# A change to a kernel

A Trainium2 kernel in raw Bass. Each change is traced through the code before it is run; then its result is given, and at the end why.

## The inputs

From the reference program:

~~~python
D_MODEL = 1024
BATCH = 1
SEQ = 256
DEPTH = 1
RNN_WIDTH = 1024
RNN_BLOCKS = 16
RNN_BLOCK_DIM = RNN_WIDTH // RNN_BLOCKS
CONV_WIDTH = 4
LRU_C = 8.0
N_HEADS = 8
HEAD_DIM = 128
ATTN_WIDTH = N_HEADS * HEAD_DIM
ROPE_DIM = HEAD_DIM // 4
ROPE_THETA = 500000.0
MOBA_BLOCK = 256
MOBA_TOPK = 3
Q_CHUNK = 256
N_EXPERTS = 32
TOP_K = 4
D_EXPERT = 1024
SWIGLU_LIMIT = 7.0
SWIGLU_ALPHA = 1.702
EXPERT_ROWS = 256
EPS = 1e-6
NEG = -1e30
kernel_name = 'hybrid_rglru_moba_moe'
_drawn_inputs = setup_inputs
def setup_inputs(seed: int = 0) -> dict:
    key = jax.random.key(seed)
    ks = jax.random.split(key, 21)
    f32 = jnp.float32
    def nrm(k, shape, scale):
        return jax.random.normal(k, shape, f32) * scale
    in_cols = 2 * RNN_WIDTH + 3 * ATTN_WIDTH + 2 * D_MODEL
    u = jax.random.uniform(ks[9], (DEPTH, RNN_WIDTH), f32, minval=0.9, maxval=0.999)
    s_lam = u ** (1.0 / LRU_C)
    return {
        'x': nrm(ks[0], (BATCH, SEQ, D_MODEL), 1.0),
        'norm_mix_g': 1.0 + nrm(ks[1], (DEPTH, D_MODEL), 0.02),
        'w_in': nrm(ks[2], (DEPTH, D_MODEL, in_cols), D_MODEL ** -0.5),
        'conv_w': nrm(ks[3], (DEPTH, CONV_WIDTH, RNN_WIDTH), CONV_WIDTH ** -0.5),
        'conv_b': nrm(ks[4], (DEPTH, RNN_WIDTH), 0.01),
        'lru_wx': nrm(ks[5], (DEPTH, RNN_BLOCKS, RNN_BLOCK_DIM, RNN_BLOCK_DIM), RNN_BLOCK_DIM ** -0.5),
        'lru_bx': nrm(ks[6], (DEPTH, RNN_WIDTH), 0.01),
        'lru_wa': nrm(ks[7], (DEPTH, RNN_BLOCKS, RNN_BLOCK_DIM, RNN_BLOCK_DIM), RNN_BLOCK_DIM ** -0.5),
        'lru_ba': nrm(ks[8], (DEPTH, RNN_WIDTH), 0.01),
        'lru_a_param': jnp.log(s_lam) - jnp.log1p(-s_lam),
        'w_proj_rnn': nrm(ks[10], (DEPTH, RNN_WIDTH, D_MODEL), RNN_WIDTH ** -0.5),
        'w_proj_attn': nrm(ks[11], (DEPTH, ATTN_WIDTH, D_MODEL), ATTN_WIDTH ** -0.5),
        'w_out': nrm(ks[12], (DEPTH, D_MODEL, D_MODEL), D_MODEL ** -0.5),
        'norm_ffn_g': 1.0 + nrm(ks[13], (DEPTH, D_MODEL), 0.02),
        'router_w': nrm(ks[14], (DEPTH, D_MODEL, N_EXPERTS), D_MODEL ** -0.5),
        'router_b': nrm(ks[15], (DEPTH, N_EXPERTS), 0.01),
        'expert_w_gu': nrm(ks[16], (DEPTH, N_EXPERTS, D_MODEL, 2 * D_EXPERT), D_MODEL ** -0.5),
        'expert_b_gu': nrm(ks[17], (DEPTH, N_EXPERTS, 2 * D_EXPERT), 0.01),
        'expert_w_down': nrm(ks[18], (DEPTH, N_EXPERTS, D_EXPERT, D_MODEL), D_EXPERT ** -0.5),
        'expert_b_down': nrm(ks[19], (DEPTH, N_EXPERTS, D_MODEL), 0.01),
        'norm_final_g': 1.0 + nrm(ks[20], (D_MODEL,), 0.02),
    }
def setup_inputs(seed=0):
    import zlib
    import numpy as np
    out = dict(_drawn_inputs(seed))
    spreads = {}
    factors = {'lru_bx': 21.683,
     'lru_ba': 34.255,
     'expert_b_gu': 8.0,
     'expert_b_down': 8.0,
     'norm_final_g': 8.727,
     'router_b': 2.706}
    for name, (base, spread) in spreads.items():
        noise = np.random.default_rng([zlib.crc32(name.encode()), seed]).standard_normal(out[name].shape)
        drawn = base * np.exp(spread * noise) if base else spread * noise
        out[name] = __import__('jax').numpy.asarray(drawn.astype(out[name].dtype))
    for name, factor in factors.items():
        out[name] = (out[name] * factor).astype(out[name].dtype)
    return out
~~~

## The kernel

This version passes the check below. Parts that the changes do not touch are left out, as marked.

~~~python
from contextlib import ExitStack
import numpy as np
import concourse.bass as bass
from concourse import mybir
D = 1024
T = 256
P = 128
KT = D // P
TT = T // P
H = 8
N_E = 32
TOP_K = 4
SLOTS = 64
# ... lines 14 to 16 left out
EPS = 1e-6
NEG = -1e30
ROPE = 32
# ... lines 20 to 28 left out
PIECES = 4
LOW, HIGH = -3.0e38, 3.0e38
V_GMIX, V_CONVW, V_CONVB, V_BX, V_BA, V_AP, V_GFFN, V_GROW, N_VEC = 0, 1, 5, 6, 7, 8, 9, 10, 11
GU_RUN = 4
DN_RUN = 4
def program(nc, x, vecs, rope, w_in, lru_wx, lru_wa, w_proj_rnn, w_proj_attn, w_out,
            router_w, router_b, w_gu, b_gu, w_down, b_down, norm_final_g, out):
    f32, f32r, bf16, i32 = mybir.dt.float32, mybir.dt.float32r, mybir.dt.bfloat16, mybir.dt.int32
    ALU, ACT, AX = mybir.AluOpType, mybir.ActivationFunctionType, mybir.AxisListType
# ... lines 38 to 40 left out
    with ctx:
        def sb(name, shape, dt=f32):
            return ctx.enter_context(nc.sbuf_tensor(name, shape, dt))
        def sem(name):
            return ctx.enter_context(nc.semaphore(name))
# ... lines 46 to 48 left out
        def at(name, kb, shape, dt=f32):
            return nc.alloc_sbuf_tensor_at(name, shape, dt, offset=slab0 + int(kb * KB))
        land = [at(f"land{i}", 16 * i, [P, KT, 512]) for i in range(LAND)]
        w_hi = at("w_hi", 32, [P, PIECES, KT, P], f32r)
        w_lo = at("w_lo", 48, [P, PIECES, KT, P], f32r)
        w_hi_rows = at("w_hi_rows", 32, [P, PIECES, 2, 512], f32r)
        w_lo_rows = at("w_lo_rows", 48, [P, PIECES, 2, 512], f32r)
# ... lines 56 to 71 left out
        mix_hi, mix_lo = at("mix_hi", 168, [P, KT, T], f32r), at("mix_lo", 176, [P, KT, T], f32r)
        x1T, hn = at("x1T", 184, [P, KT, T]), at("hn", 168, [P, TT, D])
# ... lines 74 to 76 left out
        sq_out = at("sq_out", 192, [P, TT, D], bf16)
        x_sb = at("x_sb", 160, [P, TT, D])
        gu = [[at(f"gu{par}_{m}", 96 * par + 32 * m, [P, GU_RUN, 2 * D]) for m in range(2)] for par in range(2)]
        dn = [at(f"dn{h}", 64 + 16 * h, [P, DN_RUN, D]) for h in range(2)]
        gfin = at("gfin", 160, [P, D])
        actT = at("actT", 164, [P, 4, P])
        y_sb = at("y_sb", 166, [P, 512])
        g1, l1, act_s = (at(n, 168 + 2 * i, [P, 512]) for i, n in enumerate(("g1", "l1", "act_s")))
        wT = [at(f"wT{i}", 174 + i, [P, T]) for i in range(2)]
        xg = at("xg", 176, [P, 512])
        sel_g = [at(f"sel_g{i}", 178 + i, [P, TT, P]) for i in range(2)]
        sel = [at(f"sel{i}", 180 + i / 4, [P, TT, SLOTS], bf16) for i in range(2)]
        bsel = [at(f"bsel{i}", 180.5 + i / 4, [P, SLOTS]) for i in range(2)]
        dn_last = [at(f"dn_last{h}", 16 * h, [P, DN_RUN, D]) for h in range(2)]
        actT_last, y_last = at("actT_last", 176, [P, 4, P]), at("y_last", 170, [P, 512])
        y_hold = at("y_hold", 168, [P, 4, HALF])
        squares = at("squares", 184, [P, TT, D], bf16)
        fin = at("fin", 188, [P, TT, D])
        part = [at(f"part{i}", 184 + 4 * i, [P, TT, D], bf16) for i in range(3)]
        b4 = at("b4", 196, [P, HALF])
        bdn4, gT4 = at("bdn4", 200, [P, HALF]), at("gT4", 202, [P, T])
        sel0 = at("sel0", 203.25, [P, TT, SLOTS])
        lg, rep = at("lg", 181, [P, TT, 36]), at("rep", 181.5, [P, TT, 36])
        mask, ex = at("mask", 182, [P, TT, N_E]), at("ex", 182.25, [P, TT, N_E])
        m8, v8 = at("m8", 182.5, [P, TT, 8]), at("v8", 182.5625, [P, TT, 8])
        maskb = at("maskb", 182.625, [P, TT, N_E], bf16)
        gates4 = at("gates4", 182.75, [P, TT, 4, N_E])
        zrow = at("zrow", 203, [1, P], bf16)
        gates, pos = sb("gates", [P, TT, N_E + 1]), sb("pos", [P, TT, N_E + 1])
        vec = sb("vec", [P, N_VEC, KT])
        rw = sb("rw", [P, KT, N_E])
        rbb = sb("rbb", [P, N_E])
        ident = sb("ident", [P, P])
        tri = sb("tri", [P, P], bf16)
        ones = sb("ones", [P, P], bf16)
        iota = sb("iota", [P, SLOTS])
        ident4 = sb("ident4", [P, N_E + 1])
        stat = sb("stat", [P, 72])
        ss, rstd = stat[:, 0:2], stat[:, 2:4]
        ss2, rstd2 = stat[:, 4:6], stat[:, 6:8]
        ss3, rstd3 = stat[:, 8:10], stat[:, 10:12]
        negm, gsum, rsum = stat[:, 12:14], stat[:, 14:16], stat[:, 16:18]
# ... lines 119 to 124 left out
        spu = stat[:, 48:56]
        sp2 = stat[:, 56:64]
        ss2p = stat[:, 64:68].rearrange("p (t n) -> p t n", t=TT)
        cnt_i = sb("cnt_i", [1, 1], i32)
        ps = ctx.enter_context(nc.psum_tensor("ps", [P, 8, 512], f32))
        hn_rows = hn[:, :, :].rearrange("q t (k p) -> q t k p", k=KT)
        x_rows = x_sb[:, :, :].rearrange("q t (p k) -> q t k p", k=KT)
        def by_rows(t):
            return t.rearrange("q (j p) -> q j p", j=DN_RUN)
# ... lines 134 to 140 stand in the diff
        gu_landed = [[sem(f"gu_landed{p}_{m}") for m in range(2)] for p in range(2)]
        early_landed = [[sem(f"early_landed{p}_{m}") for m in range(4)] for p in range(2)]
        dn_landed = [sem(f"dn_landed{h}") for h in range(2)]
        (vec_landed, rope_landed, wx_landed, wa_landed, b4_landed, rw_landed, rbb_landed,
         bdn_landed, gfin_landed, out_landed) = (sem(n + "_landed") for n in (
             "vec", "rope", "wx", "wa", "b4", "rw", "rbb", "bdn", "gfin", "out"))
        rot_landed = [sem("rotq_landed"), sem("rotk_landed")]
        consts_ready, bd_zeroed, pool_step = sem("consts_ready"), sem("bd_zeroed"), sem("pool_step")
        iota_ready, zrow_ready = sem("iota_ready"), sem("zrow_ready")
        bias_ready, dve_step = sem("bias_ready"), sem("dve_step")
        ss_ready, var_ready, sd_ready, xs_ready = (sem(n) for n in ("ss_ready", "var_ready", "sd_ready", "xs_ready"))
        xT_filled, xT_ready = sem("xT_filled"), sem("xT_ready")
        xT_hi = sem("xT_hi")
        ss1_ready, xs1_ready = sem("ss1_ready"), sem("xs1_ready")
        absap_ready, expap_ready, cc_ready = sem("absap_ready"), sem("expap_ready"), sem("cc_ready")
        xc_ready, rope_done = sem("xc_ready"), sem("rope_done")
        gates_filled, gates_read, tanh_done, a_ready = (sem(n) for n in (
            "gates_filled", "gates_read", "tanh_done", "a_ready"))
        zsig_ready, sxc_ready, a2_ready, m2_ready, mult_ready, gelu_ready, hg_ready, hghi_ready, hglo_ready = (
            sem(n) for n in ("zsig_ready", "sxc_ready", "a2_ready", "m2_ready", "mult_ready", "gelu_ready",
                             "hg_ready", "hghi_ready", "hglo_ready"))
        s_filled, negmax_ready, p_exp, p_ready = (sem(n) for n in (
            "s_filled", "negmax_ready", "p_exp", "p_ready"))
        pT_filled, pT_ready, o_filled, ohi_ready, o_ready = (sem(n) for n in (
            "pT_filled", "pT_ready", "o_filled", "ohi_ready", "o_ready"))
        mixr_done, mixsum_ready, mixT_filled, mixhi_ready, mix_ready = (sem(n) for n in (
            "mixr_done", "mixsum_ready", "mixT_filled", "mixhi_ready", "mix_ready"))
        first_half = sem("first_half")
        x1_ready, ss2_ready, var2_ready, sd2_ready, rstd2_ready, hn_ready = (sem(n) for n in (
            "x1_ready", "ss2_ready", "var2_ready", "sd2_ready", "rstd2_ready", "hn_ready"))
        x1T_filled, x1T_ready, x1T_last, rw_scaled, sel0_ready = (sem(n) for n in (
            "x1T_filled", "x1T_ready", "x1T_last", "rw_scaled", "sel0_ready"))
        part0_ready, rest_ready, part1_ready, parts_ready = (sem(n) for n in (
            "part0_ready", "rest_ready", "part1_ready", "parts_ready"))
        lg_filled, negm_ready, ex_ready, mask_ready, pos_filled, pos_ready = (sem(n) for n in (
            "lg_filled", "negm_ready", "ex_ready", "mask_ready", "pos_filled", "pos_ready"))
        gates_ready, count_ready, gT_filled, gT_ready, y_opened = (sem(n) for n in (
            "gates_ready", "count_ready", "gT_filled", "gT_ready", "y_opened"))
        sel_ready, gathered, xg_ready = sem("sel_ready"), sem("gathered"), sem("xg_ready")
        gu_used, dn_used, gu_read = sem("gu_used"), sem("dn_used"), sem("gu_read")
        wT_filled, wT_ready, glu_ready, sig_ready, t_ready, act_ready = (sem(n) for n in (
            "wT_filled", "wT_ready", "glu_ready", "sig_ready", "t_ready", "act_ready"))
        actT_filled, actT_ready, y_ready = sem("actT_filled"), sem("actT_ready"), sem("y_ready")
        added, held = sem("added"), sem("held")
        last_landed = [sem(f"last_landed{i}") for i in range(4)]
        moe_done, ss3_ready, sd3_ready, fin_ready = (sem(n) for n in (
# ... lines 187 to 189 left out
        def most_rows(eng):
            eng.wait_ge(count_ready, 1)
# ... lines 192 to 210 left out
        def _(sp):
            for t in range(TT):
                sp.dma_start(x_sb[:, t, :], x[0, t * P:(t + 1) * P, :]).then_inc(x_landed[t], 16)
# ... lines 214 to 324 left out
        def _(pool):
            steps = [0]
            def link(ins):
                steps[0] += 1
                ins.then_inc(pool_step, 1)
                pool.wait_ge(pool_step, steps[0])
# ... lines 331 to 346 left out
            for q in range(4):
                ins = pool.affine_select(out=ident4[:, :], in_=ident4[:, :], compare_op=ALU.not_equal, fill=1.0,
# ... lines 349 to 357 left out
        def _(pe):
            mm = nc.tensor.matmul
# ... lines 360 to 387 left out
            def by_rows_of(h, bank, src_hi, src_lo, mixing=False, between=None):
                for c in range(2):
                    q = 2 * h + c
                    p = q % PIECES
                    ks = (2 * p, 2 * p + 1)
# ... lines 393 to 396 left out
                    def times_hi(t, src):
                        rows = slice(t * P, (t + 1) * P)
# ... lines 399 to 401 left out
                    def times_lo(t):
                        rows = slice(t * P, (t + 1) * P)
# ... lines 404 to 416 left out
                    elif end:
                        for t in range(TT):
# ... lines 419 to 423 left out
                            if t == 0 and h >= 32:
                                last.then_inc(first_half, 1)
                    else:
# ... lines 427 to 429 left out
                        pe.wait_ge(lo_ready, q + 1)
# ... lines 431 to 434 left out
                last.then_inc(filled, 1)
            def lru_gates(j):
# ... lines 437 to 444 left out
                mm(ps[:, b, T:2 * T], wa_bd[:, j, :], xc[:, j, :], start=True, stop=True).then_inc(gates_filled, 1)
# ... lines 446 to 451 left out
            def scores(i):
# ... lines 453 to 459 left out
                mm(ps[:, 4 + i % 2, P:384], q[:, P:T], k, start=True, stop=True).then_inc(s_filled, 1)
# ... lines 461 to 468 left out
            def times_v(i):
# ... lines 470 to 478 left out
                mm(o[:, P:T], v1, pT[i % 2][:, T:384], start=False, stop=True).then_inc(o_filled, 1)
            for h in range(16, 20):
# ... lines 481 to 485 left out
                by_rows_of(h, h // 2 % 2 * 2, x_hi, x_lo)
            for i in range(H):
# ... lines 488 to 490 left out
                by_rows_of(h, h // 2 % 2 * 2, x_hi, x_lo)
# ... lines 492 to 497 left out
            for h in range(28, 32):
                if h % 2 == 0:
                    pe.wait_ge(evicted, h + 2)
                by_rows_of(h, h // 2 % 2 * 2, hg_hi, hg_lo)
                if h == 28:
                    times_v(H - 1)
            def turn_mix(b):
                pe.wait_ge(mixr_done, 4)
                pe.wait_ge(mixsum_ready, 2 * b + 2)
                for j in (2 * b, 2 * b + 1):
                    for c in range(2):
                        for t in range(TT):
                            last = nc.tensor.transpose(ps[:, j, c * T + t * P:c * T + (t + 1) * P],
                                                       z_ga[:, t, (2 * j + c) * P:(2 * j + c + 1) * P], ident[:, :])
                    last.then_inc(mixT_filled, 1)
            pe.wait_ge(o_ready, H)
            for h in range(32, 36):
                by_rows_of(h, 4 + h // 2 % 2 * 2, o_hi, o_lo)
# ... lines 516 to 559 stand in the diff
            mm(ps[:, 7, 64:96], ones[:, :], maskb[:, 0, :], start=True, stop=False)
            mm(ps[:, 7, 64:96], ones[:, :], maskb[:, 1, :], start=False, stop=True).then_inc(pos_filled, 1)
            keep_clock(3, 3)
            def gather(buf, bank=6):
                for k in range(KT):
                    for n, (t, q) in enumerate((t, q) for t in range(TT) for q in range(3)):
# ... lines 566 to 584 stand in the diff
                    last = nc.tensor.transpose(ps[:, 7, t * P:(t + 1) * P], gates4[:, t], ident[:, :])
                last.then_inc(gT_filled, 1)
                pe.wait_ge(gT_ready, 1)
                pe.wait_ge(bdn_landed, 64)
                for q in range(4):
                    t, rows = q // 2, slice(32 * q, 32 * q + 32)
                    mm(ps[:, q, :], gT4[rows, t * P:(t + 1) * P], bdn4[rows, :], start=False, stop=False)
            def combine(par, t, y=y_sb, stop=False):
                for h in range(2):
                    last = mm(ps[:, 2 * t + h, :], wT[par][64 * h:64 * h + 64, t * P:(t + 1) * P],
# ... lines 595 to 615 stand in the diff
                        for c in range(2):
                            for h in range(2):
                                last = mm(ps[64 * h:64 * h + 64, 4 + c, :], xg[:, k * SLOTS:(k + 1) * SLOTS],
# ... lines 619 to 624 stand in the diff
                for t in range(TT):
                    last = nc.tensor.transpose(ps[:, bank, t * P:(t + 1) * P], sel_g[par][:, t, :], ident[:, :])
                last.then_inc(wT_filled, 1)
            def turn_act(E, par):
                pe.wait_ge(act_ready, E + (par + 1))
                for j in range(4):
                    last = nc.tensor.transpose(ps[:, 7, j * P:(j + 1) * P], act_s[:, j * P:(j + 1) * P], ident[:, :])
                last.then_inc(actT_filled, 1)
            def down(half, bank=6, src=actT, js=range(DN_RUN), dn=dn):
                for j in js:
                    for h in range(2):
                        last = mm(ps[64 * h:64 * h + 64, bank, :], src[:, j, half * SLOTS:(half + 1) * SLOTS],
                                  dn[half][:, j, h * HALF:(h + 1) * HALF],
                                  start=half == 0 and j == 0, stop=half == 1 and j == DN_RUN - 1)
                return last
            def expert(E, X, par, meanwhile=None, first=False, at_once=False, early=0):
                up(E, X, par, first, early, at_once)
                turn_weights(X, par)
                pe.wait_ge(sel_ready, X + (par + 2))
                if not first:
# ... lines 645 to 649 left out
                elif at_once:
                    keep_clock(7, 5)
                if not (first or at_once):
                    combine(1 - par, 0)
                turn_act(E, par)
                if first or at_once:
# ... lines 656 to 659 left out
                pe.wait_ge(xg_ready, X + (par + 2))
                for half in range(2):
                    pe.wait_ge(dn_landed[half], 16 * E + 16 * (par + 1) - 16 * at_once)
                    down(half).then_inc(dn_used, 1)
# ... lines 664 to 667 left out
            def step(E, par, first=False):
# ... lines 669 to 673 left out
                if not first:
                    for half in range(2):
                        pe.wait_ge(dn_landed[half], 16 * (E + par))
                        down(half).then_inc(dn_used, 1)
                pe.wait_ge(gu_read, E + (par + 2))
                turn_weights(E, par, 5)
                pe.wait_ge(xg_ready, E + (par + 2))
# ... lines 681 to 684 left out
            def last_step():
# ... lines 686 to 691 left out
                pe.wait_ge(gu_read, e + 2)
# ... lines 693 to 740 left out
        def _(act):
# ... lines 742 to 785 left out
            for k in range(KT):
                if k % 2 == 0:
                    act.wait_ge(xT_filled, k // 2 + 1)
                A(x_hi[:, k, :], ps[:, 4 + k // 2, (k % 2) * T:(k % 2 + 1) * T], ACT.Copy,
                  scale=vec[:, V_GMIX, k:k + 1]).then_inc(xT_hi, 1)
# ... lines 791 to 799 left out
            def swap_rope(i, z):
                act.wait_ge(evicted, 4 + 12 + 4 * i)
                for half in range(2):
                    act.dma_start(rot[i][16 * half:16 * half + 16, :, :],
                                  z[16 * (1 - half):16 * (1 - half) + 16, :, :]).then_inc(rot_landed[i], 16)
# ... lines 805 to 813 left out
            for h in range(9, 11):
                turn(h)
                for j in range(4 * (h - 9), 4 * (h - 9) + 4):
                    A(th[:, j, :], sa[:, j, :], ACT.Tanh, scale=cpos[:, j:j + 1]).then_inc(tanh_done, 1)
            act.wait_ge(tanh_done, KT)
            for h in range(11, 13):
# ... lines 820 to 822 left out
                for j in range(4 * (h - 11), 4 * (h - 11) + 4):
                    A(sa[:, j, :], sa[:, j, :], ACT.Exp, scale=cneg[:, j:j + 1]).then_inc(a_ready, 1)
# ... lines 825 to 830 left out
            A(th[:, :, :], th[:, :, :], ACT.Sqrt).then_inc(mult_ready, 1)
# ... lines 832 to 846 left out
            def keep_pT(i):
# ... lines 848 to 850 left out
                A(pT[i % 2][:, :], ps[:, 6, 0:384], ACT.Copy).then_inc(pT_ready, 1)
            def keep_o(i):
                act.wait_ge(o_filled, i + 1)
                A(o_hi[:, i, :], ps[:, 7, 0:T], ACT.Copy).then_inc(ohi_ready, 1)
            exps(0)
            for i in range(1, H + 1):
# ... lines 857 to 862 left out
                if i == 1:
                    act.wait_ge(hg_ready, 1)
                    A(hg_hi[:, :, :], z_gate[:, :, :], ACT.Copy).then_inc(hghi_ready, 1)
# ... lines 866 to 870 left out
            def keep_mix(j):
                act.wait_ge(mixT_filled, j + 1)
                A(mix_hi[:, 2 * j:2 * j + 2, :], ps[:, j, :].rearrange("p (c t) -> p c t", c=2),
                  ACT.Copy).then_inc(mixhi_ready, 1)
# ... lines 875 to 883 left out
            def square(n, t, columns):
                A(sq_out[:, t, columns], x_sb[:, t, columns], ACT.Square,
                  accum_out=ss2p[:, t, n:n + 1]).then_inc(ss2_ready, 1)
            def keep_x1T(n):
                act.wait_ge(x1T_filled, n + 1)
                A(x1T[:, 2 * n:2 * n + 2, :], ps[:, n, :].rearrange("p (c t) -> p c t", c=2),
                  ACT.Copy).then_inc(x1T_ready, 1)
            A(spare, spare, ACT.Sqrt)
            for t in range(TT):
                act.wait_ge(x1_ready, t + 1)
# ... lines 894 to 906 stand in the diff
                A(ex[:, t, :], lg[:, t, 0:N_E], ACT.Exp, bias=negm[:, t:t + 1]).then_inc(ex_ready, 1)
            act.wait_ge(hn_ready, TT)
            for t in range(TT):
                A(part[0][:, t, :], hn[:, t, :], ACT.Copy).then_inc(part0_ready, 1)
            for t in range(TT):
                act.wait_ge(rest_ready, t + 1)
                A(part[1][:, t, :], hn[:, t, :], ACT.Copy).then_inc(part1_ready, 1)
            A(spare, spare, ACT.Sigmoid)
            def expert(E, par, meanwhile=None):
                act.wait_ge(wT_filled, E + (par + 1))
                A(wT[par][:, :], ps[:, 7, 0:T], ACT.Copy).then_inc(wT_ready, 1)
                act.wait_ge(glu_ready, E + (par + 1))
                A(act_s[:, :], g1[:, :], ACT.Sigmoid, scale=ALPHA).then_inc(sig_ready, 1)
# ... lines 920 to 922 left out
                A(y_sb[:, :], ps[:, 6, :], ACT.Copy).then_inc(y_ready, 1)
            def keep_gates():
                act.wait_ge(gT_filled, 1)
                A(gT4[:, :], ps[:, 7, 0:T], ACT.Copy).then_inc(gT_ready, 1)
# ... lines 927 to 932 left out
            def step(E, par, first=False):
                act.wait_ge(glu_ready, E + (par + 1))
                A(act_s[:, :], g1[:, :], ACT.Sigmoid, scale=ALPHA).then_inc(sig_ready, 1)
                if not first:
                    act.wait_ge(dn_used, 2 * E + 2 * par)
                    A(y_sb[:, :], ps[:, 6, :], ACT.Copy).then_inc(y_ready, 1)
                act.wait_ge(wT_filled, E + (par + 1))
                A(wT[par][:, :], ps[:, 5, 0:T], ACT.Copy).then_inc(wT_ready, 1)
            step(STEPS, 0, first=True)
# ... lines 942 to 948 left out
            A(act_s[:, :], g1[:, :], ACT.Sigmoid, scale=ALPHA).then_inc(sig_ready, 1)
            act.wait_ge(wT_filled, E + 2)
            A(wT[1][:, :], ps[:, 5, 0:T], ACT.Copy).then_inc(wT_ready, 1)
            act.wait_ge(dn_used, 2 * (E + 1))
            A(y_sb[:, :], ps[:, 6, :], ACT.Copy).then_inc(y_ready, 1)
            act.wait_ge(dn_used, 2 * (E + 2))
            A(y_last[:, :], ps[:, 4, :], ACT.Copy).then_inc(y_ready, 1)
# ... lines 956 to 962 left out
            for t in range(TT):
# ... lines 964 to 967 left out
                A(rstd3[:, t:t + 1], ss3[:, t:t + 1], ACT.Sqrt, scale=1.0 / D, bias=eps).then_inc(sd3_ready, 1)
# ... lines 969 to 971 left out
        def _(dve):
            V = nc.vector
            steps = [0]
            def link(ins):
                steps[0] += 1
                ins.then_inc(dve_step, 1)
                dve.wait_ge(dve_step, steps[0])
            def rsqrt_mean(total, r, t, summed, var):
                dve.wait_ge(summed, t + 1)
                V.tensor_scalar(r[:, t:t + 1], total[:, t:t + 1], 1.0 / D, EPS, ALU.mult, ALU.add).then_inc(var, 1)
# ... lines 982 to 991 left out
            V.reciprocal(rstd, rstd).then_inc(var_ready, 1)
            dve.wait_ge(var_ready, 1)
            V.tensor_scalar(xs[:, 0, :], x_sb[:, 0, :], rstd[:, 0:1], None, ALU.mult).then_inc(xs_ready, 1)
# ... lines 995 to 998 left out
            def split_lo(q):
                dve.wait_ge(hi_ready, q + 1)
# ... lines 1001 to 1024 left out
            def conv(j):
# ... lines 1026 to 1032 left out
                for back in (1, 2, 3):
                    ins = V.scalar_tensor_tensor(out=xc[:, j, back:T], in0=z[:, 0:T - back],
# ... lines 1035 to 1056 left out
            def scan(js):
                for j in js:
                    ins = V.tensor_tensor_scan(out=xc[:, j, :], data0=sa[:, j, :], data1=sx[:, j, :], initial=0.0,
# ... lines 1060 to 1143 left out
            def bank(b):
                return ps[:, b, :].rearrange("p (c t) -> p c t", c=2)
            dve.wait_ge(zsig_ready, 1)
            for b in range(2):
                split_both(30 + 2 * b)
                split_both(31 + 2 * b)
                dve.wait_ge(filled, 28 + 2 * b + 2)
# ... lines 1151 to 1153 left out
            def add_attention(b):
                for t in range(TT):
                    if t == 0:
                        dve.wait_ge(first_half, b + 1)
                    else:
                        dve.wait_ge(filled, 32 + 2 * b + 2)
                    z = z_ga[:, t, 512 * b:512 * b + 512]
                    link(V.tensor_tensor(z, z, ps[:, 4 + 2 * b + t, :], ALU.mult))
                    V.tensor_tensor(z, z, z_gr[:, t, 512 * b:512 * b + 512], ALU.add).then_inc(mixsum_ready, 1)
            def leave_mix(j):
                dve.wait_ge(mixhi_ready, j + 1)
                V.tensor_tensor(mix_lo[:, 2 * j:2 * j + 2, :], bank(j), mix_hi[:, 2 * j:2 * j + 2, :].bitcast(f32),
                                ALU.subtract).then_inc(mix_ready, 1)
# ... lines 1167 to 1173 left out
            split_both(36)
            add_attention(1)
            split_lo(2 * 37)
            leave_mix(2)
            leave_mix(3)
            split_lo(2 * 37 + 1)
            split_both(38)
            dve.wait_ge(filled, 38)
            for t in range(TT):
# ... lines 1183 to 1225 stand in the diff
                                   scalar=1.0, in1=mask[:, :, :], op0=ALU.add, op1=ALU.mult).then_inc(pos_ready, 1)
            dve.wait_ge(pos_ready, 1)
            dve.wait_ge(iota_ready, 1)
            for t in range(TT):
                ins = V.tensor_scalar(sel0[:, t, :], iota[:, :], pos[:, t, 0:1], None, ALU.is_equal)
# ... lines 1231 to 1247 stand in the diff
                                          iota[:, :].unsqueeze(1).to_broadcast([P, 2, SLOTS]),
                                          pos[:, t, ds(e, 1)], gates[:, t, ds(e, 1)], ALU.is_equal, ALU.mult)
                ins.then_inc(sel_ready, 1)
            def build(e, buf):
                V.tensor_copy(bsel[buf][:, :], ident4[:, ds(e, 1)].to_broadcast([P, SLOTS]))
                for t in range(TT):
                    V.tensor_scalar(sel[buf][:, t, :], iota[:, :], pos[:, t, ds(e, 1)], None, ALU.is_equal)
                weigh(buf, e)
            V.memset(stat[:, 30:31], 0.0).then_inc(gu_read, 1)
            def take_tokens(bank=6):
                V.tensor_tensor(xg[:, :].rearrange("p (k s) -> p k s", k=KT),
# ... lines 1259 to 1273 stand in the diff
            for t in range(TT):
                dve.wait_ge(part1_ready, t + 1)
                V.tensor_tensor(part[2][:, t, :], hn[:, t, :], part[1][:, t, :], ALU.subtract).then_inc(parts_ready, 1)
            dve.wait_ge(parts_ready, TT)
            def activation(E, par):
                dve.wait_ge(gu_used, 4 * E + 4 * (par + 1))
                V.tensor_scalar(by_rows(g1[:, :]), by_columns(ps[:, 4, :]), LIMIT, None, ALU.min).then_inc(glu_ready, 1)
                V.tensor_scalar(by_rows(l1[:, :]), by_columns(ps[:, 5, :]), LIMIT, -LIMIT, ALU.min, ALU.max).then_inc(gu_read, 1)
                dve.wait_ge(gu_read, E + (par + 2))
                V.scalar_tensor_tensor(out=l1[:, :], in0=l1[:, :], scalar=1.0, in1=g1[:, :], op0=ALU.add, op1=ALU.mult).then_inc(
# ... lines 1284 to 1290 left out
            def expert(E, X, e, par, bank=6):
                build(e + (par + 1), 1 - par)
                activation(E, par)
                dve.wait_ge(gathered, X + (par + 2))
                take_tokens(bank)
# ... lines 1296 to 1309 left out
            def again(p):
                dve.wait_ge(moe_done, TT)
                V.tensor_copy(y_hold[:, :, :], ps[:, 0:4, :]).then_inc(held, 1)
                V.tensor_scalar(pos[:, :, :], pos[:, :, :], -float(SLOTS), None, ALU.add).then_inc(pos_ready, 1)
                dve.wait_ge(pos_ready, p + 1)
                build(0, 0)
                dve.wait_ge(gathered, PER_PASS * p)
# ... lines 1317 to 1332 left out
def kernel(**inputs):
# ... lines 1334 to 1336 left out
    rows = [a["norm_mix_g"][0], *a["conv_w"][0], a["conv_b"][0], a["lru_bx"][0], a["lru_ba"][0], a["lru_a_param"][0],
            a["norm_ffn_g"][0], a["norm_ffn_g"][0].reshape(P, KT).T.reshape(D)]
    vecs = np.ascontiguousarray(np.stack(rows).reshape(N_VEC, KT, P).transpose(2, 0, 1).reshape(P, N_VEC * KT))
    half = ROPE // 2
# ... lines 1341 to 1359 left out
~~~

## The check

Each version is built for the chip and then run in the instruction-level simulator with its race detector on. The run must end, and the outputs must be finite and agree with the reference within bounds. A version can fail by a data race, a semaphore race, a deadlock, NaN or inf, wrong values, a read of memory that it has not written, or a refusal by the build. The simulator fills memory that was never written with NaN and refuses most reads of bytes that still belong to an earlier tile. The race detector takes semaphore waits and drains, with what follows from them, as order. Queue order serves between TensorE's matmuls and transposes, except in the row-tile case below; on another engine it does not order a compute instruction's write after an earlier compute instruction's read, whatever the distance. It also counts as data races, when nothing orders them, two engines on one PSUM bank and 32-partition quadrant, reads included; two matmuls from different row tiles of one tiling mode into one bank and quadrant; and two Pool instructions in which different Q7 cores both read or both write the same 16 partitions, the cores being counted from each operand's start partition. A wait on an engine's compute instruction covers its earlier compute instructions. Most reads of SBUF or PSUM bytes last written under another tensor's name are refused, padding included.

## Change 1, to the kernel above

~~~diff
--- before.py
+++ after.py
@@ -134,7 +134,7 @@
         def by_columns(t):
             return t.rearrange("q (p j) -> q j p", j=DN_RUN)
         x_landed = [sem(f"x_landed{t}") for t in range(TT)]
-        gathered_half, xg_half = sem("gathered_half"), sem("xg_half")
+        gathered_part, xg_part = sem("gathered_part"), sem("xg_part")
         first_landed, spare_ready = [sem(f"first_landed{i}") for i in range(2)], sem("spare_ready")
         w_landed = [sem(f"w_landed{i}") for i in range(LAND)]
         hi_ready, lo_ready, filled, evicted = sem("hi_ready"), sem("lo_ready"), sem("filled"), sem("evicted")
@@ -516,44 +516,76 @@
                 if h == 34:
                     turn_mix(0)
             def transpose_x1(n):
-                pe.wait_ge(x1_ready, n // 2 * 2 + 2)
+                pe.wait_ge(x1_ready, 2)
                 for c in range(2):
                     for t in range(TT):
                         last = nc.tensor.transpose(ps[:, n, c * T + t * P:c * T + (t + 1) * P],
                                                    x_sb[:, t, (2 * n + c) * P:(2 * n + c + 1) * P], ident[:, :])
                 last.then_inc(x1T_filled, 1)
-            def logits(n):
-                if n < 3:
-                    pe.wait_ge(x1T_ready, max(n + 1, TT))
-                else:
-                    pe.wait_ge(x1T_last, 1)
+            def transpose_rest(t):
+                pe.wait_ge(x1_ready, 2 + t + 1)
+                for c in range(4):
+                    last = nc.tensor.transpose(ps[:, 2 + t, c * P:(c + 1) * P],
+                                               x_sb[:, t, (4 + c) * P:(5 + c) * P], ident[:, :])
+                last.then_inc(x1T_filled, 1)
+            def logits(t, ks):
+                for k in ks:
+                    last = mm(ps[:, t, 0:N_E], x1T[:, k, t * P:(t + 1) * P], rw[:, k, :],
+                              start=k == 0, stop=k == KT - 1)
+                return last
+            def last_block():
                 for t in range(TT):
-                    for k in (2 * n, 2 * n + 1):
-                        last = mm(ps[:, t, 0:N_E], x1T[:, k, t * P:(t + 1) * P], rw[:, k, :],
-                                  start=n == 0 and k == 0, stop=n == 3 and k == KT - 1)
-                if n == 3:
-                    last.then_inc(lg_filled, 1)
-            def turn_first_x1():
-                transpose_x1(0)
-                transpose_x1(1)
+                    rows = slice(t * P, (t + 1) * P)
+                    for p in range(PIECES):
+                        q = 2 * 38 + p
+                        if t == 0:
+                            pe.wait_ge(hi_ready, q + 1)
+                        for k in (2 * p, 2 * p + 1):
+                            mm(ps[:, 6 + t, :], mix_hi[:, k, rows], w_hi_rows[:, p, k % 2, :], start=k == 0, stop=False)
+                            mm(ps[:, 6 + t, :], mix_lo[:, k, rows], w_hi_rows[:, p, k % 2, :], start=False, stop=False)
+                        if t == 0:
+                            pe.wait_ge(lo_ready, q + 1)
+                        for k in (2 * p, 2 * p + 1):
+                            last = mm(ps[:, 6 + t, :], mix_hi[:, k, rows], w_lo_rows[:, p, k % 2, :],
+                                      start=False, stop=k == KT - 1)
+                        if (t, p) == (0, 2):
+                            transpose_x1(0)
+                            transpose_x1(1)
+                        if (t, p) == (0, 3):
+                            last.then_inc(first_half, 1)
+                        if (t, p) == (1, 0):
+                            transpose_rest(0)
+                        if (t, p) == (1, 1):
+                            pe.wait_ge(rw_scaled, 1)
+                            pe.wait_ge(x1T_ready, 2)
+                            for half in range(TT):
+                                logits(half, range(4))
+                        if (t, p) == (1, 2):
+                            pe.wait_ge(x1T_ready, 3)
+                            logits(0, range(4, KT)).then_inc(lg_filled, 1)
+                last.then_inc(filled, 2)
             by_rows_of(36, 4, mix_hi, mix_lo, mixing=True, between=lambda: turn_mix(1))
             by_rows_of(37, 4, mix_hi, mix_lo, mixing=True)
-            by_rows_of(38, 6, mix_hi, mix_lo, between=turn_first_x1)
-            pe.wait_ge(rw_scaled, 1)
-            by_rows_of(39, 6, mix_hi, mix_lo, between=lambda: logits(0))
-            logits(1)
-            transpose_x1(2)
-            transpose_x1(3)
-            logits(2)
+            last_block()
+            transpose_rest(1)
             def open_y(t):
                 for h in range(2):
                     last = mm(ps[:, 2 * t + h, :], ident[:, :], x_sb[:, t, h * HALF:(h + 1) * HALF],
                               start=True, stop=False)
                 last.then_inc(y_opened, 1)
-            logits(3)
+            def add_bias(par):
+                for c in range(2):
+                    for h in range(2):
+                        rows = slice(32 * (2 * c + h), 32 * (2 * c + h) + 32)
+                        mm(ps[64 * h:64 * h + 64, 4 + c, :], bsel[par][rows, :], b4[rows, :], start=True, stop=False)
+            pe.wait_ge(bias_ready, 2)
+            pe.wait_ge(b4_landed, 64)
+            add_bias(0)
+            pe.wait_ge(x1T_last, 1)
+            logits(1, range(4, KT)).then_inc(lg_filled, 1)
             pe.wait_ge(zrow_ready, 1)
             keep_clock(3, 5)
-            pe.wait_ge(mask_ready, 1)
+            pe.wait_ge(mask_ready, TT)
             mm(ps[:, 7, 0:N_E], tri[:, :], maskb[:, 0, :], start=True, stop=True)
             mm(ps[:, 7, N_E:2 * N_E], ones[:, :], maskb[:, 0, :], start=True, stop=False)
             mm(ps[:, 7, N_E:2 * N_E], tri[:, :], maskb[:, 1, :], start=False, stop=True)
@@ -566,19 +598,20 @@
                         last = mm(ps[:, bank, k * SLOTS:(k + 1) * SLOTS], part[q][:, t, k * P:(k + 1) * P],
                                   sel[buf][:, t, :], start=n == 0, stop=n == 3 * TT - 1)
                 last.then_inc(gathered, 1)
+            def gather_first(q):
+                if q == 1:
+                    pe.wait_ge(count_ready, 1)
+                if q >= 2:
+                    pe.wait_ge(xg_part, q - 1)
+                for j in range(2):
+                    for t in range(TT):
+                        last = mm(ps[:, 6 + q % 2, j * SLOTS:(j + 1) * SLOTS], hn[:, t, (2 * q + j) * P:(2 * q + j + 1) * P],
+                                  sel0[:, t, :], start=t == 0, stop=t == TT - 1)
+                last.then_inc(gathered if q == 3 else gathered_part, 1)
             pe.wait_ge(sel0_ready, 1)
             pe.wait_ge(hn_ready, TT)
-            for half in range(2):
-                if half == 1:
-                    pe.wait_ge(count_ready, 1)
-                for j in range(4):
-                    k = 4 * half + j
-                    for t in range(TT):
-                        last = mm(ps[:, 6 + half, j * SLOTS:(j + 1) * SLOTS], hn[:, t, k * P:(k + 1) * P],
-                                  sel0[:, t, :], start=t == 0, stop=t == TT - 1)
-                last.then_inc((gathered_half, gathered)[half], 1)
-            pe.wait_ge(bias_ready, 2)
-            pe.wait_ge(b4_landed, 64)
+            gather_first(0)
+            gather_first(1)
             def add_b_down():
                 pe.wait_ge(gates_ready, 1)
                 for t in range(TT):
@@ -595,21 +628,18 @@
                               y[64 * h:64 * h + 64, :], start=False, stop=stop)
                 return last
             def up(E, X, par, first=False, early=0, over=False):
-                if first:
-                    pe.wait_ge(xg_half, 1)
-                else:
+                if not first:
                     pe.wait_ge(xg_ready, X + (par + 1))
-                pe.wait_ge(gu_read, E + (par + 1))
-                for c in range(2):
-                    for h in range(2):
-                        rows = slice(32 * (2 * c + h), 32 * (2 * c + h) + 32)
-                        mm(ps[64 * h:64 * h + 64, 4 + c, :], bsel[par][rows, :], b4[rows, :], start=True, stop=False)
+                    pe.wait_ge(gu_read, E + (par + 1))
+                    add_bias(par)
                 for m in range(4):
                     if early:
                         pe.wait_ge(early_landed[par][m], 16 * early)
                     elif m % 2 == 0:
                         pe.wait_ge(gu_landed[par][m // 2], 8 * E - 16 - 16 * (over and par))
-                    if first and m == 2:
+                    if first and m < 3:
+                        pe.wait_ge(xg_part, m + 1)
+                    elif first:
                         pe.wait_ge(xg_ready, 1)
                     for r in range(2):
                         k = 2 * m + r
@@ -619,6 +649,9 @@
                                           gu[par][m // 2][:, m % 2 * 2 + r, c * D + h * HALF:c * D + (h + 1) * HALF],
                                           start=False, stop=k == KT - 1)
                     last.then_inc(gu_used, 1)
+                    if first and m == 0:
+                        gather_first(2)
+                        gather_first(3)
             def turn_weights(X, par, bank=7):
                 pe.wait_ge(parts_ready, TT)
                 pe.wait_ge(sel_ready, X + (par + 1))
@@ -894,13 +927,17 @@
                 square(0, t, slice(0, 512))
             keep_x1T(0)
             keep_x1T(1)
-            for t in range(TT):
-                act.wait_ge(x1_ready, TT + t + 1)
-                square(1, t, slice(512, 1024))
-            keep_x1T(2)
+            act.wait_ge(x1_ready, 3)
+            square(1, 0, slice(512, 1024))
+            act.wait_ge(x1T_filled, 3)
+            A(x1T[:, 4:8, 0:P], ps[:, 2, :].rearrange("p (c t) -> p c t", c=4), ACT.Copy).then_inc(x1T_ready, 1)
             act.wait_ge(var2_ready, 1)
-            A(rstd2, rstd2, ACT.Sqrt).then_inc(sd2_ready, 1)
-            act.wait_ge(rstd2_ready, 1)
+            A(rstd2[:, 0:1], rstd2[:, 0:1], ACT.Sqrt).then_inc(sd2_ready, 1)
+            act.wait_ge(x1_ready, 4)
+            square(1, 1, slice(512, 1024))
+            act.wait_ge(var2_ready, 2)
+            A(rstd2[:, 1:2], rstd2[:, 1:2], ACT.Sqrt).then_inc(sd2_ready, 1)
+            act.wait_ge(rstd2_ready, 2)
             A(hn_rows[:, 1], x_rows[:, 1], ACT.Copy, scale=rstd2[:, 1:2]).then_inc(hn_ready, 1)
             act.wait_ge(negm_ready, 1)
             for t in range(TT):
@@ -1183,43 +1220,44 @@
                 half = x_sb[:, t, 0:512]
                 V.tensor_tensor(half, half, ps[:, 4 + t, :], ALU.add).then_inc(x1_ready, 1)
             split_both(39)
-            for t in range(TT):
-                if t == 0:
-                    dve.wait_ge(first_half, 3)
-                else:
-                    dve.wait_ge(filled, 40)
+            def add_last(t):
                 half = x_sb[:, t, 512:1024]
                 V.tensor_tensor(half, half, ps[:, 6 + t, :], ALU.add).then_inc(x1_ready, 1)
-            dve.wait_ge(mix_ready, 4)
-            dve.wait_ge(filled, 40)
+            def mean_square(t, squares):
+                dve.wait_ge(ss2_ready, squares)
+                link(V.tensor_tensor(ss2[:, t:t + 1], ss2p[:, t, 0:1], ss2p[:, t, 1:2], ALU.add))
+                V.tensor_scalar(rstd2[:, t:t + 1], ss2[:, t:t + 1], 1.0 / D, EPS, ALU.mult, ALU.add).then_inc(var2_ready, 1)
+            def root(t):
+                dve.wait_ge(sd2_ready, t + 1)
+                V.reciprocal(rstd2[:, t:t + 1], rstd2[:, t:t + 1]).then_inc(rstd2_ready, 1)
+                dve.wait_ge(rstd2_ready, t + 1)
+            def choose(t):
+                dve.wait_ge(lg_filled, t + 1)
+                link(V.scalar_tensor_tensor(out=lg[:, t, 0:N_E], in0=ps[:, t, 0:N_E], scalar=rstd2[:, t:t + 1],
+                                            in1=rbb[:, :], op0=ALU.mult, op1=ALU.add))
+                link(V.max(m8[:, t, :], lg[:, t, 0:N_E]))
+                link(V.tensor_copy(v8[:, t, 0:TOP_K], m8[:, t, 0:TOP_K]))
+                link(V.match_replace(rep[:, t, :], v8[:, t, :], lg[:, t, :], HIGH))
+                V.tensor_scalar(maskb[:, t, :], rep[:, t, 0:N_E], HIGH, None, ALU.is_equal).then_inc(mask_ready, 1)
             V.memset(lg[:, :, N_E:36], LOW)
             V.memset(v8[:, :, TOP_K:8], LOW)
             dve.wait_ge(iota_ready, 1)
             V.tensor_copy(bsel[0][:, :], ident4[:, 0:1].to_broadcast([P, SLOTS])).then_inc(bias_ready, 1)
+            dve.wait_ge(first_half, 3)
+            add_last(0)
+            mean_square(0, 3)
+            root(0)
+            V.tensor_scalar(hn_rows[:, 0], x_rows[:, 0], rstd2[:, 0:1], None, ALU.mult).then_inc(hn_ready, 1)
+            dve.wait_ge(rbb_landed, 16)
+            choose(0)
+            dve.wait_ge(filled, 40)
+            add_last(1)
             dve.wait_ge(x1T_filled, 4)
-            V.tensor_copy(x1T[:, 6:8, :], bank(3)).then_inc(x1T_last, 1)
-            dve.wait_ge(ss2_ready, 2 * TT)
-            link(V.reduce_sum(ss2, ss2p, AX.X))
-            V.tensor_scalar(rstd2, ss2, 1.0 / D, EPS, ALU.mult, ALU.add).then_inc(var2_ready, 1)
-            dve.wait_ge(sd2_ready, 1)
-            V.reciprocal(rstd2, rstd2).then_inc(rstd2_ready, 1)
-            dve.wait_ge(rstd2_ready, 1)
-            V.tensor_scalar(hn_rows[:, 0], x_rows[:, 0], rstd2[:, 0:1], None, ALU.mult).then_inc(hn_ready, 1)
-            dve.wait_ge(lg_filled, 1)
-            dve.wait_ge(rbb_landed, 16)
-            for t in range(TT):
-                ins = V.scalar_tensor_tensor(out=lg[:, t, 0:N_E], in0=ps[:, t, 0:N_E],
-                                             scalar=rstd2[:, t:t + 1], in1=rbb[:, :], op0=ALU.mult, op1=ALU.add)
-            link(ins)
-            for t in range(TT):
-                ins = V.max(m8[:, t, :], lg[:, t, 0:N_E])
-            link(ins)
+            V.tensor_copy(x1T[:, 4:8, P:T], ps[:, 3, :].rearrange("p (c t) -> p c t", c=4)).then_inc(x1T_last, 1)
+            mean_square(1, 4)
+            root(1)
+            choose(1)
             V.tensor_scalar(negm, m8[:, :, 0], -1.0, None, ALU.mult).then_inc(negm_ready, 1)
-            link(V.tensor_copy(v8[:, :, 0:TOP_K], m8[:, :, 0:TOP_K]))
-            for t in range(TT):
-                ins = V.match_replace(rep[:, t, :], v8[:, t, :], lg[:, t, :], HIGH)
-            link(ins)
-            V.tensor_scalar(maskb[:, :, :], rep[:, :, 0:N_E], HIGH, None, ALU.is_equal).then_inc(mask_ready, 1)
             link(V.tensor_scalar(mask[:, :, :], rep[:, :, 0:N_E], HIGH, None, ALU.is_equal))
             dve.wait_ge(pos_filled, 1)
             V.scalar_tensor_tensor(out=pos[:, :, 0:N_E], in0=ps[:, 7, 0:2 * N_E].rearrange("p (t e) -> p t e", t=TT),
@@ -1231,17 +1269,18 @@
             ins.then_inc(sel0_ready, 1)
             link(V.reduce_max(cmax, ps[0:1, 7, 64:96], AX.X))
             V.tensor_copy(cnt_i[:, :], cmax).then_inc(count_ready, 1)
-            dve.wait_ge(ex_ready, TT)
-            link(V.tensor_tensor(ex[:, :, :], ex[:, :, :], mask[:, :, :], ALU.mult))
-            for t in range(TT):
-                ins = V.reduce_sum(gsum[:, t:t + 1], ex[:, t, :], AX.X)
-            link(ins)
-            link(V.reciprocal(rsum, gsum))
-            for t in range(TT):
-                V.tensor_scalar(gates[:, t, 0:N_E], ex[:, t, :], rsum[:, t:t + 1], None, ALU.mult)
-                ins = V.tensor_scalar(gates4[:, t], ex[:, t, :].unsqueeze(1).to_broadcast([P, 4, N_E]),
-                                      rsum[:, t:t + 1], None, ALU.mult)
-            ins.then_inc(gates_ready, 1)
+            def gate_weights():
+                dve.wait_ge(ex_ready, TT)
+                link(V.tensor_tensor(ex[:, :, :], ex[:, :, :], mask[:, :, :], ALU.mult))
+                for t in range(TT):
+                    ins = V.reduce_sum(gsum[:, t:t + 1], ex[:, t, :], AX.X)
+                link(ins)
+                link(V.reciprocal(rsum, gsum))
+                for t in range(TT):
+                    V.tensor_scalar(gates[:, t, 0:N_E], ex[:, t, :], rsum[:, t:t + 1], None, ALU.mult)
+                    ins = V.tensor_scalar(gates4[:, t], ex[:, t, :].unsqueeze(1).to_broadcast([P, 4, N_E]),
+                                          rsum[:, t:t + 1], None, ALU.mult)
+                ins.then_inc(gates_ready, 1)
             def weigh(buf, e):
                 for t in range(TT):
                     ins = V.tensor_scalar(sel_g[buf][:, t, :].rearrange("p (d s) -> p d s", d=2),
@@ -1259,15 +1298,22 @@
                                 ps[:, bank, :].rearrange("p (k s) -> p k s", k=KT),
                                 vec[:, V_GROW, :].unsqueeze(2).to_broadcast([P, KT, SLOTS]), ALU.mult).then_inc(
                     xg_ready, 1)
-            for half in range(2):
-                dve.wait_ge((gathered_half, gathered)[half], 1)
-                V.tensor_tensor(xg[:, half * 256:(half + 1) * 256].rearrange("p (k s) -> p k s", k=4),
-                                ps[:, 6 + half, 0:256].rearrange("p (k s) -> p k s", k=4),
-                                vec[:, V_GROW, 4 * half:4 * half + 4].unsqueeze(2).to_broadcast([P, 4, SLOTS]),
-                                ALU.mult).then_inc((xg_half, xg_ready)[half], 1)
-                if half == 0:
-                    dve.wait_ge(gates_ready, 1)
-                    weigh(0, 0)
+            def take_first(q):
+                if q < 3:
+                    dve.wait_ge(gathered_part, q + 1)
+                else:
+                    dve.wait_ge(gathered, 1)
+                V.tensor_tensor(xg[:, q * P:(q + 1) * P].rearrange("p (k s) -> p k s", k=2),
+                                ps[:, 6 + q % 2, 0:P].rearrange("p (k s) -> p k s", k=2),
+                                vec[:, V_GROW, 2 * q:2 * q + 2].unsqueeze(2).to_broadcast([P, 2, SLOTS]),
+                                ALU.mult).then_inc(xg_ready if q == 3 else xg_part, 1)
+            take_first(0)
+            take_first(1)
+            gate_weights()
+            dve.wait_ge(gates_ready, 1)
+            take_first(2)
+            take_first(3)
+            weigh(0, 0)
             for t in range(TT):
                 dve.wait_ge(part0_ready, t + 1)
                 V.tensor_tensor(hn[:, t, :], hn[:, t, :], part[0][:, t, :], ALU.subtract).then_inc(rest_ready, 1)
~~~

### Trace

1. Hunks in order.
- 134: `gathered_half`, `xg_half` become `gathered_part`, `xg_part`.
- 516: `transpose_x1` waits `x1_ready` 2. `transpose_rest`, `logits(t, ks)`, `last_block` and `add_bias` are new. Blocks 38 and 39 merge, token tile 0 first. Banks 0 to 7 and semaphores `first_half`, `filled`, `x1T_filled`, `lg_filled` are touched.
- 566: `gather_first(q)`, banks 6 and 7, four quarters.
- 595 and 619: `up` with `first` waits on quarters, and quarters 2 and 3 are gathered after m == 0.
- 894: ACT squares and roots per token tile, and copies half of `x1T` from bank 2.
- 1183: DVE does the last add, mean square, root and top-k per tile. The memsets of `lg` and `v8` and the copy into `bsel[0]` now come before the wait on `filled` 40. `mix_ready` 4 is no longer waited there.
- 1231 and 1259: `gate_weights` is a function, and `take_first` works by quarters.

2. Indices of `last_block`. `q = 2 * 38 + p` gives 76, 77, 78, 79 for p = 0..3. The old blocks gave q = 76, 77 (h = 38) and 78, 79 (h = 39), with `p = q % PIECES` = 0..3, so the weight slots match. k covers 0..7, and `start` holds only at the first matmul of bank 6 + t. `filled` stands at 38 and gains 2 at the end, reaching the 40 that the DVE waits on.

3. `first_half`. `add_attention(b)` waits for 1 and 2, and the old wait at block 39 was for 3. The new increment at (t, p) = (0, 3) supplies the third. The `mixing` branch is left out, but the old wait of 3 for block 39 fits no increment there.

4. Does the interleaving deadlock? At (0, 2) PE waits `x1_ready` 2, which comes from the DVE adds after `filled` 38. At (0, 3) it waits `lo_ready` 80, from `split_both(39)`. At (1, 0) `transpose_rest(0)` waits `x1_ready` 3, which `add_last(0)` gives after `first_half` 3, already raised. At (1, 1) `x1T_ready` 2 comes from `keep_x1T(0)` and `keep_x1T(1)`. At (1, 2) `x1T_ready` 3 comes from ACT after `x1T_filled` 3. `rw_scaled` is raised in omitted lines. No cycle appears.

5. PSUM. Logits open in banks 0 and 1 after `x1T_ready` 2, so ACT has finished reading those banks. Bank 2 holds the rest of tile 0, bank 3 that of tile 1. `add_last(0)` reads bank 6 while PE writes bank 7. `choose(0)` reads bank 0 after `lg_filled` 1, and the later logits go to bank 1. `add_bias(0)` writes banks 4 and 5, which DVE read before `x1_ready` 2. These close.

6. SBUF overlays of what moved earlier. `mix_hi` is at 168 with 8*256*4 = 8 KiB, so 168 to 176. `mix_lo` is 176 to 184. One k is 1 KiB. `hn` is 168 to 176. `lg` is at 181, `v8` at 182.5, `bsel[0]` at 180.5, `m8` at 182.5 - 8*8 bytes apart from `v8`: correction, `m8` is at 182.5 and `v8` at 182.5625. All of these lie inside `mix_lo`. The old order had `dve.wait_ge(filled, 40)` ahead of all of them. Is there a replacement?

7. DVE's printed order after the change is `split_both(39)`, `V.memset(lg[:, :, N_E:36], LOW)`, `V.memset(v8[:, :, TOP_K:8], LOW)`, `dve.wait_ge(iota_ready, 1)`, the copy into `bsel[0]`, and only then `dve.wait_ge(first_half, 3)`. The `lg` memset writes words 32..35 and 68..71 from 181 KiB, which are `mix_lo[:, 5, 32:36]` and `mix_lo[:, 5, 68:72]`. PE reads them at (0, 2) with k = 5: `mm(ps[:, 6 + t, :], mix_lo[:, k, rows], ...)`, rows 0..127. The only printed PE signal after that read that DVE waits on is `first_half` 3, which stands after the memset. `split_both(39)` overwrites weight slots 2 and 3, last used by block 37, so nothing about it needs the (0, 2) matmuls. In fact PE at (0, 2) itself waits for `hi_ready` 79 from the splitting of block 39. So the read and the memset are unordered: a write after read across engines.

8. The same for tile 1. `bsel[0]` at 180.5 covers words 128..191 of k = 4, read at (1, 2). `v8` at 182.5625 starts at word 144 of k = 6. Its two 4-word tails are words 148..151 and 156..159, read at (1, 3). These two writes precede `add_last(0)` on DVE, whose `x1_ready` 3 gates PE's (1, 0), so there the order is fixed: PE reads `mix_lo` bytes last written as `bsel[0]` or `v8`. That would be a refused read or, in the bytes of `v8`, a value of -3.0e38, but it comes later than step 7.

9. `hn`. `V.tensor_scalar(hn_rows[:, 0], ...)` writes 168 to 172, which is `mix_hi` k = 0..3. It waits on `first_half` 3, `ss2_ready` 3, `sd2_ready` 1 and `rstd2_ready` 1. The latest PE point behind `sd2_ready` 1 is `x1T_filled` 3, raised at (1, 0). PE reads `mix_hi[:, 2]` and `[:, 3]` for tile 1 at (1, 1), which nothing orders before the write. That is a second race. `hn_rows[:, 1]` waits `rstd2_ready` 2, behind `filled` 40, and closes.

10. `choose(0)` then writes `lg`, `rep`, `m8` and `maskb` in 181 to 183, after `lg_filled` 1, raised at (1, 2). PE's (1, 3) reads of `mix_lo` k = 6 and 7 are still open against `m8`, `v8` and `maskb`.

11. The first quarters. `gather_first(0)` and `(1)` fill banks 6 and 7, and bank 7 is protected by `count_ready`. `gather_first(2)` waits `xg_part` 1 and `(3)` waits `xg_part` 2. DVE runs `take_first(0)`, `take_first(1)`, `gate_weights`, `take_first(2)`. `up` needs `xg_part` 1, then 2, 3, and `xg_ready` 1. That closes.

12. Ranking. The `lg` memset against the (0, 2) matmul on `mix_lo` k = 5 is met first and is unordered on any schedule. If PE has read already, the memset is a write after an unordered read. If not, the read races the write and also meets another tensor's bytes. Next come the forced foreign bytes at (1, 2), then `hn` against `mix_hi`. The forecast is a data race, with the refused read as the main alternative label.

Verdict before the run: it fails with a data race (chance of passing: 3 in 100).

### Result

The version failed with a data race.

~~~text
RaceCondition: Single-core race (core 0)
WRITE(lg_125) without proper synchronization with prior op READ(mix_lo_80) which is PE instruction #1460, but this WRITE is only synchronized with PE instructions through #1444.
Prior Instruction I-2223 :  PE Matmult out=[dt.float32@ps_set+3072:[[4096, 128], [1, 512]]] in=[dt.float32r@w_hi_rows_53_set+2560:[[4096, 128], [1, 512]], dt.float32r@mix_lo_80_set+1280:[[2048, 128], [1, 128]]] start_tensor_calc=False stop_tensor_calc=False tile_size=(128, 128) tile_position=(0, 0) 
Current Instruction I-5342 : DVE Memset out=[dt.float32@lg_125_set+32:[[72, 128], [36, 2], [1, 4]]] mode=Const constant=4284592614 
~~~

## Trying a fix

Step 7 found it: `mix_lo` offset 1280 is k = 5 of tile 0, bank 6 is 3072, and `lg` offset 32 is the early memset. Steps 8 to 10 name its siblings. One repair place serves all: `filled` 40 must precede every overlay write, with `mix_ready` 4 restored.

~~~diff
--- before.py
+++ after.py
@@ -1240,17 +1240,18 @@
                 link(V.match_replace(rep[:, t, :], v8[:, t, :], lg[:, t, :], HIGH))
                 V.tensor_scalar(maskb[:, t, :], rep[:, t, 0:N_E], HIGH, None, ALU.is_equal).then_inc(mask_ready, 1)
+            dve.wait_ge(first_half, 3)
+            add_last(0)
+            mean_square(0, 3)
+            root(0)
+            dve.wait_ge(mix_ready, 4)
+            dve.wait_ge(filled, 40)
+            add_last(1)
             V.memset(lg[:, :, N_E:36], LOW)
             V.memset(v8[:, :, TOP_K:8], LOW)
             dve.wait_ge(iota_ready, 1)
             V.tensor_copy(bsel[0][:, :], ident4[:, 0:1].to_broadcast([P, SLOTS])).then_inc(bias_ready, 1)
-            dve.wait_ge(first_half, 3)
-            add_last(0)
-            mean_square(0, 3)
-            root(0)
             V.tensor_scalar(hn_rows[:, 0], x_rows[:, 0], rstd2[:, 0:1], None, ALU.mult).then_inc(hn_ready, 1)
             dve.wait_ge(rbb_landed, 16)
             choose(0)
-            dve.wait_ge(filled, 40)
-            add_last(1)
             dve.wait_ge(x1T_filled, 4)
             V.tensor_copy(x1T[:, 4:8, P:T], ps[:, 3, :].rearrange("p (c t) -> p c t", c=4)).then_inc(x1T_last, 1)
~~~

The last matmul of `last_block` raises `filled` to 40, so the wait covers every read of `mix_hi` and `mix_lo` before `lg`, `v8`, `bsel[0]`, `hn` and `choose(0)` write there. Tile 0's add, mean square and root still run beside tile 1. No cycle appears: up to that increment PE needs only `x1_ready` 3 and ACT's copies, and `bias_ready` is awaited later. What remains is a hidden fault in the gathers or in left-out lines, so passing is likely. Chance of passing: 80 in 100.

The patched version passed the check.

The pass confirms that waiting for `filled` 40 removes the reported race; the patched version was not run on a chip. The patch cures the fault but gives up the overlap of tile 0's `choose(0)` and `hn_rows[:, 0]` with tile 1. No run tests `mix_ready` 4 alone. "`filled` 40 must precede every overlay write" is too strict: the writes of `v8`, `m8` and `maskb` need it, since PE reads `mix_lo` k = 6 at (1, 3), but `lg_filled` 1, raised at (1, 2), already covers the reads under `hn_rows[:, 0]`, the `lg` memset and `bsel[0]`. "PE needs only `x1_ready` 3 and ACT's copies" is false: `last_block` also waits on `hi_ready`, `lo_ready` and `rw_scaled`.

## Why change 1 failed

The deciding rule, from the check, is that semaphore waits or drains, with what follows from them, must order a write after another engine's earlier read of the same bytes. In the passing kernel `dve.wait_ge(filled, 40)` stood ahead of the memsets.

A chip would be harmed too. The engines run independently, and the code puts the `bsel[0]` copy and the `v8` memset before PE's tile 1 reads of the same bytes on every schedule, through `x1_ready` 3, so wrong operands enter the product (not run).

The trace in hindsight. The forecast was right, by the true cause, in step 7. Step 6 is false in "All of these lie inside `mix_lo`": `hn`, at 168 to 176, lies over `mix_hi`. Step 10 is false in "reads of `mix_lo` k = 6 and 7 are still open against `m8`, `v8` and `maskb`": all three lie in 182.5 to 182.75, inside k = 6 alone. Step 1 is false in "copies half of `x1T` from bank 2": `x1T[:, 4:8, 0:P]` is four of eight k and half of the tokens, a quarter. Step 7 is false in calling `first_half` 3 the only later PE signal that DVE waits on: `lg_filled`, `filled` 40 and `x1T_filled` 4, among others, also follow the read, but they stand after the memset, so its conclusion holds. Step 3 leans on the left-out `mixing` branch raising no `first_half` (the increment under `elif end` is printed), and step 4 on the left-out increments of `rw_scaled`, `hi_ready` and `lo_ready`. The patched version's pass supports the no-cycle finding of step 4, since PE's waits are unchanged, though the patch moves some of DVE's. The second fault, `hn_rows[:, 0]` over `mix_hi` in step 9, is not shown by a run; in the patched version that write stands after `filled` 40.

To carry over. When writes are hoisted above a wait so that work overlaps a matmul block, list the byte range of each hoisted destination against the operands that block still reads, find the PE signal that covers the last such read, and see that the write stands after a wait for it, direct or through other waits.
